# A change to a kernel

A Trainium2 kernel in raw Bass. Each change is traced through the code before it is run; then its result is given, and at the end why.

## The inputs

From the reference program:

~~~python
D_MODEL = 1024
BATCH = 1
SEQ = 256
DEPTH = 1
N_MIXERS = 2
MLSTM_HEADS = 4
MLSTM_DK = 128
MLSTM_DV = D_MODEL // MLSTM_HEADS
MLSTM_CHUNK = 128
QK_WIDTH = MLSTM_HEADS * MLSTM_DK
V_WIDTH = MLSTM_HEADS * MLSTM_DV
N_GATE_COLS = 4 * MLSTM_HEADS
MLSTM_IN_WIDTH = 2 * QK_WIDTH + 2 * V_WIDTH + N_GATE_COLS
FORGET_BIAS = 3.0
POOL_WINDOWS = (2, 4, 8, 16)
POOL_GROUPS = len(POOL_WINDOWS)
POOL_GROUP_WIDTH = D_MODEL // POOL_GROUPS
D_FF = 4 * D_MODEL
PLE_DIM = 256
N_MLSTM_LAYERS = (DEPTH + N_MIXERS - 1) // N_MIXERS
N_POOL_LAYERS = DEPTH // N_MIXERS
EPS = 1e-6
CHUNK = 64
Q_BLOCK = 128
FOX_HEADS = 8
FOX_HEAD_DIM = 64
FOX_WIDTH = FOX_HEADS * FOX_HEAD_DIM
RWKV_HEADS = 8
RWKV_HEAD_DIM = 64
RWKV_WIDTH = RWKV_HEADS * RWKV_HEAD_DIM
W_LORA = 64
A_LORA = 64
G_LORA = 128
GN_EPS = 64e-5
PEER_HEADS = 8
PEER_N_KEYS = 128
PEER_N_EXPERTS = PEER_N_KEYS * PEER_N_KEYS
PEER_HALF = 128
PEER_TOPK = 16
PEER_TOKEN_BLOCK = 128
DN_ALPHA = (2 * DEPTH) ** 0.25
LN_EPS = 1e-5
def setup_inputs(seed=0):
    out = dict(first_inputs(seed))
    for name, value in second_inputs(seed + 1).items():
        if name != "x":
            out[name + "_2"] = value
    return out
def setup_inputs(seed=0):
    import zlib
    import numpy as np
    out = dict(_drawn_inputs(seed))
    spreads = {}
    factors = {'norm_ple': 5.877,
     'ple_gate_b': 26.945,
     'fox_f_bias_2': 38.144,
     'rwkv_w2_2': 8.0,
     'rwkv_k_k_2': 37.732,
     'rwkv_k_a_2': 3.901,
     'rwkv_ln_g_2': 4.872,
     'rwkv_ln_b_2': 33.527,
     'ln1_b_2': 3.963,
     'ln2_b_2': 5.682}
    for name, (base, spread) in spreads.items():
        noise = np.random.default_rng([zlib.crc32(name.encode()), seed]).standard_normal(out[name].shape)
        drawn = base * np.exp(spread * noise) if base else spread * noise
        out[name] = __import__('jax').numpy.asarray(drawn.astype(out[name].dtype))
    for name, factor in factors.items():
        out[name] = (out[name] * factor).astype(out[name].dtype)
    return out
~~~

## The kernel

This version passes the check below. Parts that the changes do not touch are left out, as marked.

~~~python
from contextlib import ExitStack
import concourse.bass as bass
from concourse import mybir
ALU = mybir.AluOpType
ACT = mybir.ActivationFunctionType
F32 = mybir.dt.float32
F32R = mybir.dt.float32r
BF16 = mybir.dt.bfloat16
U32 = mybir.dt.uint32
AX_X = mybir.AxisListType.X
P = 128
S = 256
NT = S // P
D = 1024
# ... lines 15 to 29 left out
PH, NK, TOPK = 8, 128, 16
LISTS = 2 * PH
SETS = ((96, 32),)
TS = sum(n for _, n in SETS)
TD = S - TS
STEPS = TS
PICKS = sum(P // n for _, n in SETS)
IJG_AT = 13
HOT_END = NK // 4 - 1
HOT_AT = HOT_END - TD // 16
KEPT = 64
W0, W1 = 54, 4 * HOT_AT - 2
EARLY = 8
DOT_AT = [W1 + 1 - EARLY + k for k in range(EARLY)] + [
    4 + k * 54 // (STEPS - EARLY) for k in range(STEPS - EARLY)]
ADD_AT = [64 + k * 58 // STEPS for k in range(STEPS)]
ROWS = 3 if len(SETS) == 1 else 4
# ... lines 47 to 61 left out
COUNTS = [
    ("qk", 8), ("v", 8), ("o", 8), ("mix_out", 8), ("w1", 32), ("w2", 32), ("ple", 2), ("ple_gate", 8),
    ("rwkv", RW_CHUNKS), ("fox_qk", 8), ("fox_v", 4), ("gates", 16), ("p_fox", 4), ("p_rwkv", 4), ("w_o", 8),
    ("keys", 2), ("peer_q", 16), ("u", NK), ("v_table", NK),
# ... lines 66 to 101 left out
def bass_blocks(nc, weights, x_in, p_in, vec_in, rows_in, gate_w_in, lora_in, mb_in, fb_in, out, rest_dram, x2_dram, u_rows):
    with ExitStack() as ctx:
        base = 16512
        slab = ctx.enter_context(nc.sbuf_tensor("slab", [P, 53208], F32))
        def at(name, shape, dt, offset):
            return nc.alloc_sbuf_tensor_at(name, shape, dt, offset=base + offset)
# ... lines 108 to 113 left out
        C0 = 73984
        iota_f = at("iota_f", [P, P], F32, C0)
        ST = at("ST", [P, P], F32, C0 + 512)
        ident = at("ident", [P, P], F32, C0 + 1024)
        vec = at("vec", [P, N_VEC], F32, C0 + 1536)
        RB = at("RB", [P, S], F32, C0 + 2048)
        IT = at("IT", [P, TD], F32, C0 + 3072 + 4 * TD)
        JT = at("JT", [P, TD], F32, C0 + 3072 + 8 * TD)
        GH = at("GH", [P, TD], F32R, C0 + 3072 + 12 * TD)
        GQ = at("GQ", [P, TD], F32, C0 + 3072 + 0 * TD)
        SPARSE = C0 + 3072 + 16 * TD
# ... lines 125 to 131 left out
        fbias = at("fbias", [FH, 1], F32, C0 + 7232)
        mbias = at("mbias", [MH, 4], F32, C0 + 7264)
        eps_c = at("eps_c", [P, 4], F32, C0 + 7296)
# ... lines 135 to 187 left out
        fr = at("fr", [FH, 3, S], F32, C0 + 4160)
# ... lines 189 to 207 left out
        GL = at("GL", [P, NPAIR, NCH], F32, C0 + 7328)
# ... lines 209 to 212 left out
        inv = {k: at(f"inv_{k}", [P, NCH * NPAIR, CH_T], F32, v) for k, v in INV_AT.items()}
        inv["X"] = MINV
        UNITS = NCH * NPAIR // 2
        HU = UNITS // 2
        def product_of(half, h2, crossed):
            rows = slice(64 * (h2 ^ crossed), 64 * (h2 ^ crossed) + 64)
            return PS[rows, 2 * half + h2, 0:HU * CH_T]
        def units_of(half, crossed):
            return slice(UNITS * half + HU * crossed, UNITS * half + HU * crossed + HU)
        VZ = at("VZ", [P, NPAIR, NCH, 2, CH_T], F32, A0 + 8192)
        ZS = at("ZS", [P, NPAIR, RN], F32, A0 + 45056)
        S2 = at("S2", [P, NPAIR, P], F32, A0 + 47104)
        YT = at("YT", [P, 4, S], F32, A0 + 90112)
        YC = at("YC", [P, 4, S], F32, A0 + 94208)
        LG1 = at("LG1", [P, D], F32, A0 + 24576)
        LB1 = at("LB1", [P, D], F32, A0 + 28672)
        HS = at("HS", [P, NK, TD], F32, A0)
        R0 = A0 + 65536
        QH = at("QH", [P, 4, S], F32R, R0)
        QL = at("QL", [P, 4, S], F32R, R0 + 4096)
        KK = at("KK", [P, 2, 2, D], F32R, R0 + 16384)
        SC = at("SC", [P, NT, LISTS, NK], F32, R0 + 32768)
        cand = at("cand", [P, PH, TOPK, TOPK], F32, R0 + 49152)
        rest_q = at("rest_q", [P, 2, S], F32, R0 + 8192)
        tv = at("tv", [P, LISTS, TOPK], F32, R0)
        ti = at("ti", [P, LISTS, TOPK], U32, R0 + 1024)
        tif = at("tif", [P, LISTS, TOPK], F32, R0 + 2048)
        bv = at("bv", [P, NT, PH, TOPK], F32, R0 + 9216)
        be = at("be", [P, NT, PH, TOPK], F32, R0 + 10240)
        bp = at("bp", [P, PH, TOPK], U32, R0 + 3584)
        bai = at("bai", [P, PH, TOPK], U32, R0 + 4096)
        bbi = at("bbi", [P, PH, TOPK], U32, R0 + 4608)
# ... lines 245 to 251 stand in the diff
        LATE = A0 + NK * TD * 4
# ... lines 253 to 258 stand in the diff
        dense_y = at("dense_y", [P, KC, S], F32, A0 + 32768)
        y_low = at("y_low", [P, 2, TD], F32, A0 + 40960)
        parked_rest = [stage, at("stage_odd", [P, 2, NK - KEPT, 8], F32, A0)]
        unit = at("unit", [P, P], F32, C0 + 1024)
        group_sum = at("group_sum", [P, len(SETS), P], F32, C0 + 1536)
        PS = ctx.enter_context(nc.psum_tensor("PS", [P, 8, 512], F32))
        iota_ps = PS[:, 3, S:S + P]
        found = PS[:, 4:8, :].rearrange("p b n -> p (b n)")
        sems = {}
        def sem(name):
            name = LATER[name][0] if name in LATER else name
            if name not in sems:
                sems[name] = ctx.enter_context(nc.semaphore(name))
            return sems[name]
        def late_at(name, value):
            return value + LATER[name][1]
        w_landed = [sem(f"w_landed{i}") for i in range(RING)]
        w_hi, w_lo, w_used = sem("w_hi"), sem("w_lo"), sem("w_used")
        def col(name, c):
            k = VEC[name] + c
            return vec[:, k:k + 1]
        def four(bank):
            return PS[:, bank:bank + 2, :].rearrange("p b (a s) -> p (b a) s", a=2)
        def tile_pair(t, b):
            return PS[:, 4 - 4 * t + b, 0:S].rearrange("p (c s) -> p c s", c=2)
        def chunked(x):
            return x.rearrange("p c (n t) -> p (c n) t", t=CH_T)
        def part(x, k):
            return x[:, :, :, k, :].rearrange("p q c t -> p (q c) t")
        def w1_bank(m):
            return (4, 5, 2, 3)[m % 4]
        def second_bank(i):
            return 0 if i == 2 else 4 + i % 3
# ... lines 292 to 301 left out
        def made(c, part_):
            b = 4 + 2 * (c % 2)
            return PS[:, b:b + 2, :].rearrange("p b (a l j) -> p l j (b a)", a=2, l=2)[:, part_]
        def at_token(x, t):
            return x[:, t:t + 1] if isinstance(t, int) else x[:, bass.ds(t, 1)]
# ... lines 307 to 331 left out
        def _(pool):
            made = sem("pool_made")
            count = [0]
            def link(ins):
                count[0] += 1
                ins.then_inc(made, 1)
                pool.wait_ge(made, count[0])
# ... lines 339 to 342 left out
            keep(ident[:, :], [[-1, P]], 0, 1, ALU.is_equal)
            nc.gpsimd.memset(eps_c[:, 1:2], GN_EPS).then_inc(sem("consts_ready"), 1)
            link(nc.gpsimd.memset(plain(sel4[:, :, :]), 1.0))
            keep(sel4[0:32, :, :], [[-1, MH], [0, P]], 0, 1, ALU.is_equal)
            keep(sel4[32:32 + MH, :, :], [[-1, MH], [0, P]], 0, 1, ALU.is_equal)
# ... lines 348 to 360 left out
            keep(sel8[0:64, :, :], [[-1, FH], [0, P]], 0, 1, ALU.is_equal)
            keep(sel8[64:64 + FH, :, :], [[-1, FH], [0, P]], 0, 1, ALU.is_equal)
# ... lines 363 to 371 left out
            link(nc.gpsimd.memset(blk_ones[64:128, 64:128], 1.0))
            link(nc.gpsimd.memset(blk16[:, :], 1.0))
            for half in range(2):
                v = blk16[64 * half:64 * half + 64, :]
                keep(v, [[-BLK, 64 // BLK], [0, BLK]], 0, 1, ALU.is_ge)
                keep(v, [[BLK, 64 // BLK], [0, BLK]], BLK - 1, -1, ALU.is_ge)
            link(nc.gpsimd.memset(head_of[:, :, :], 1.0))
            keep(head_of[:, :, :], [[2 * RN, NPAIR], [-RN, RH]], 0, 1, ALU.is_ge)
            keep(head_of[:, :, :], [[-2 * RN, NPAIR], [RN, RH]], RN - 1, -1, ALU.is_ge)
            link(nc.gpsimd.memset(resets[:, :], 1.0))
            link(nc.gpsimd.memset(resets[:, :].rearrange("p (c t) -> p c t", t=CH_T)[:, :, 0:1], 0.0))
            nc.gpsimd.iota(iota_f[:, :], [[1, P]], base=0, channel_multiplier=0,
                           allow_small_or_imprecise_dtypes=True).then_inc(sem("consts_ready"), 1)
            keys = FIRST["keys"] // RING
            with pool.Fori(early, keys) as i:
                for slot in range(RING):
                    split_low(i * RING + slot, slot)
            for n in range(keys * RING, (keys + 1) * RING):
                pool.wait_ge(w_hi, n + 1)
                nc.gpsimd.tensor_tensor(low_of(n), RAW[:, n % RING, :], plain(high_of(n)), ALU.subtract).then_inc(w_lo, 1)
            full = FIRST["v_table"] // RING
            U0, V0 = FIRST["u"], FIRST["v_table"]
            assert (U0 + W0) % RING == 0 and (U0 + W1) % RING == 0
            with pool.Fori(keys + 1, (U0 + W0) // RING) as i:
                for slot in range(RING):
                    split_low(i * RING + slot, slot)
            value_rows = weights.rearrange("n p d -> (n p) d")
            def gather(n):
                if n >= ROWS:
                    pool.wait_ge(sem("row_added"), late_at("row_added", n - ROWS + 1))
                table, k = (u_rows, n) if n < STEPS else (value_rows, n - STEPS)
                nc.gpsimd.indirect_dma_start(
                    out=gathered[:, n % ROWS, :], out_offset=None, in_=table,
# ... lines 405 to 411 stand in the diff
                for slot in range(RING):
                    split_low(i * RING + slot, slot)
            for n in range(full * RING, FIRST["v_table"]):
                split_low(n, n % RING)
            pool.wait_ge(w_used, V0)
            link(nc.gpsimd.memset(unit[:, :], 1.0))
            keep(unit[:, :], [[-1, P]], 0, 1, ALU.is_equal)
            link(nc.gpsimd.memset(group_sum[:, :, :], 0.0))
            for s, (first, n) in enumerate(SETS):
# ... lines 421 to 427 stand in the diff
                    nc.gpsimd.memset(dense_y[:, :, TD:S], 0.0).then_inc(sem("units_ready"), 1)
        @block.scalar
        def _(act):
            A = nc.scalar.activation
            feed_at = [0]
            def split_high(n, slot, used=None):
                act.wait_ge(w_landed[slot], landed_value(n))
                if used is not None:
                    act.wait_ge(w_used, used)
                nc.scalar.copy(high_of(n), RAW[:, slot, :]).then_inc(w_hi, 1)
            def landed_value(n):
                return 16 * (n // RING + 1)
            def feed(last):
                while feed_at[0] <= min(last + RING - 1, N_ITEMS - 1):
                    n = feed_at[0]
                    keys = FIRST["keys"] <= n < FIRST["keys"] + 2
                    split_high(n, n % RING, n + 1 - RING if n >= RING and not keys else None)
                    feed_at[0] += 1
            def used(n):
                feed(n)
                act.wait_ge(w_used, n + 1)
            act.dma_start(vec[:, :], vec_in).then_inc(sem("vec_landed"), 16)
            act.dma_start(gw[:, :, :], gate_w_in).then_inc(sem("gw_landed"), 16)
            act.dma_start(mbias[:, :], mb_in).then_inc(sem("gw_landed"), 16)
            act.dma_start(fbias[:, :], fb_in).then_inc(sem("gw_landed"), 16)
            def root(src, dst, msem):
                act.wait_ge(sem("ms_ready"), msem)
                A(dst, src, ACT.Sqrt).then_inc(sem("sq_ready"), 1)
            def root_table():
                A(ST[:, 127:128], ST[:, 127:128], ACT.Sqrt)
            def sumsq(r, g, tile_ready):
                k = slice(g * 512, (g + 1) * 512)
                for t in range(NT):
# ... lines 461 to 498 left out
            for rows, r in ((brow, 1), (nfin, 0)):
                act.dma_start(rows[:, :], rows_in[r:r + 1, :].broadcast_to([P, D])).then_inc(sem("params_landed"), 16)
# ... lines 501 to 761 left out
            act.dma_start(LG1[:, :], rows_in[2:3, :].broadcast_to([P, D])).then_inc(sem("ln_landed"), 16)
            act.dma_start(LB1[:, :], rows_in[3:4, :].broadcast_to([P, D])).then_inc(sem("ln_landed"), 16)
# ... lines 764 to 783 left out
            def tile_high(t, pairs):
                tokens = slice(t * P, (t + 1) * P)
                for b in pairs:
                    act.wait_ge(sem("tr_ready"), 4 * (T_X2 + t) + b + 1)
                    nc.scalar.copy(XH[:, 2 * b:2 * b + 2, tokens], tile_pair(t, b)).then_inc(
# ... lines 789 to 809 left out
            nc.scalar.copy(iota_ps, iota_f[:, :]).then_inc(sem("iota_out"), 1)
# ... lines 811 to 813 left out
            def u_evac(i, half):
                act.wait_ge(w_used, U0 + 4 * i + 2 * half + 2)
                A(HS[:, bass.ds(4 * i + 2 * half, 2), :], PS[:, half, :].rearrange("p (j s) -> p j s", j=2)[:, :, 0:TD],
                  ACT.Gelu).then_inc(sem("u_bank_free"), 1)
            def park(i, b):
                act.wait_ge(sem("gated"), 4 * i + (2 * b + 2))
                block_ = 2 * i + b
                act.dma_start(rest_dram[bass.ds(block_, 1)].rearrange("a p n -> p (a n)"),
                              stage[:, b, :, :].rearrange("p j a -> p (j a)")).then_inc(sem(f"parked{b}"), 16)
            def rest_high(i, c, first=False):
                act.wait_ge(sem("hot_used"), 8 * i + (2 * c + 2))
                if c % 2 == 0 and not first:
                    act.wait_ge(sem(f"parked{c // 2}"), 16 * i)
                nc.scalar.copy(stage[:, c // 2, :, 4 * (c % 2):4 * (c % 2) + 4],
                               made(c, 0)[:, KEPT:NK]).then_inc(sem("rest_high"), 1)
# ... lines 829 to 864 left out
            for first, n in SETS:
                for g in range(P // n):
                    act.dma_start(chosen[n * g:n * g + n, :, picked:picked + n],
                                  found_late[first:first + n, :, n * g:n * g + n]).then_inc(sem("chosen_landed"), 16)
                picked += n
            act.wait_ge(sem("x2_stored"), 16)
            for s, (first, n) in enumerate(SETS):
                for g in range(P // n):
                    act.dma_start(x_late[s][n * g:n * g + n, :], x2_dram[first:first + n, D:2 * D]).then_inc(
                        sem("chosen_landed"), 16)
            nc.scalar.copy(IT[:, :], PS[:, 2, 0:TD])
            nc.scalar.copy(JT[:, :], PS[:, 2, S:S + TD])
            nc.scalar.copy(GH[:, :], PS[:, 3, 0:TD]).then_inc(sem("ijgT_ready"), 1)
            with act.Fori(IJG_AT, HOT_AT) as i:
                u_body(i)
            u_body(HOT_AT, parks=0)
            with act.Fori(HOT_AT + 1, HOT_END) as i:
                u_body(i, parks=1)
            rest_high(TD // 16 - 1, 3)
            V0 = FIRST["v_table"]
            def value_high(j):
                slot = (V0 + j) % RING
                act.wait_ge(w_landed[slot], 16 * ((V0 + j) // RING + 1))
                act.wait_ge(w_used, V0 + j + 1 - RING)
                nc.scalar.copy(WH[:, slot, :], RAW[:, slot, :]).then_inc(w_hi, 1)
            def c_high(j):
                if j >= RING:
                    act.wait_ge(w_used, V0 + j + 1 - RING)
                nc.scalar.copy(CHL[j % RING][:, 0, :], HS[:, j, 0:TD]).then_inc(sem("ch_ready"), 1)
            def fetch(r):
                act.dma_start(parked_rest[r % 2][:, :, :, :].rearrange("p b j a -> p b (j a)"),
                              rest_dram[2 * r:2 * r + 2].rearrange("b p n -> p b n")).then_inc(sem(f"fetched{r % 2}"), 16)
            last_u = NK // 4 - 1
            assert HOT_END == last_u
            value_high(0)
# ... lines 900 to 906 stand in the diff
            u_evac(last_u, 1)
            value_high(3)
            for j in range(2, 4):
                c_high(j)
            for b in range(2):
                act.wait_ge(sem(f"parked{b}"), 16 * (TD // 16))
            fetch(0)
            for j in range(RING, NK):
                value_high(j)
                if j == KEPT:
                    act.wait_ge(sem("rest_gated"), TD // 16)
                c_high(j)
                if j == 8:
                    fetch(1)
                r = (j - 9) // 4
                if j >= 9 and j % 4 == 1 and r + 2 < TD // 16:
                    act.wait_ge(sem("rest_gated"), r + 1)
                    fetch(r + 2)
                if j == 61:
                    act.wait_ge(sem("row_added"), late_at("row_added", STEPS))
                    A(h_s[:, :], dots[:, :], ACT.Gelu).then_inc(sem("late_hidden"), 1)
                if j == 44:
                    act.wait_ge(w_used, V0 + 40)
                    act.wait_ge(sem("x2_stored"), 16)
                    act.dma_start(LG2[:, :], rows_in[4:5, :].broadcast_to([P, D])).then_inc(sem("ln_landed"), 16)
                    act.dma_start(LB2[:, :], rows_in[5:6, :].broadcast_to([P, D])).then_inc(sem("ln_landed"), 16)
                    act.dma_start(HY[:, :, :].rearrange("p t d -> p (t d)"), x2_dram).then_inc(sem("x2_back"), 16)
            for ch in range(KC):
                act.wait_ge(sem("chunk_done"), late_at("chunk_done", ch + 1))
                if ch >= 2:
                    act.wait_ge(sem("chunk_summed"), late_at("chunk_summed", ch - 1))
                nc.scalar.copy(y_low[:, ch % 2, :], PS[:, ch, TD:2 * TD]).then_inc(sem("y_low_ready"), 1)
            layer_norm(1, 11)
        @block.tensor
        def _(pe):
            mm = nc.tensor.matmul
# ... lines 943 to 952 left out
            def roots_as_row(r, bank):
                pe.wait_ge(sem("rs_ready"), r + 1)
                for t in range(NT):
                    k = 16 + 2 * r + t
                    last = mm(PS[:, bank, t * P:(t + 1) * P], ST[:, k:k + 1].broadcast_to([P, P]), ident[:, :],
# ... lines 958 to 961 left out
            def split(pairs, dst, start, stop):
                for k, (a, b) in enumerate(pairs):
                    last = mm(dst, a, b, start=start and k == 0, stop=stop and k == len(pairs) - 1)
# ... lines 965 to 995 left out
            def item_w(n, bank, chunks=range(KC), ready=None):
                pe.wait_ge(w_lo, n + 1)
                both = PS[:, bank, :].rearrange("p (a s) -> p a s", a=2)
                for k in chunks:
# ... lines 1000 to 1002 left out
                    mm(both, wh, XHL[:, :, k, :], start=(k == 0), stop=False)
                    last = mm(PS[:, bank, 0:S], wl, XH[:, k, :], start=False, stop=(k == KC - 1))
# ... lines 1005 to 1025 left out
            def gate_rows(m):
# ... lines 1027 to 1029 left out
                if m == 3:
                    wait("grow_ready", 1)
                    for c in range(4):
                        last = mm(PS[0:MH, 1 + c // 2, (c % 2) * S:(c % 2 + 1) * S], ident[0:16, 4 * c:4 * c + 4],
# ... lines 1034 to 1062 left out
            def scores(h):
                wait("sm_ready", 2 * h - 2)
                for sb in range(NT):
                    last = mm(PS[:, 4 + h % 2, sb * S:(sb + 1) * S], qkT[:, MH + h, sb * P:(sb + 1) * P],
# ... lines 1067 to 1071 left out
                mm(PS[:, 6 + h % 2, :], sel4[:, h, :], GRS[:, :, :], start=True, stop=True).then_inc(sem("mb_mm"), 1)
            def numerators(e):
# ... lines 1074 to 1077 left out
                for t in range(NT):
                    sources = range(0, t + 1) if d == 0 else range(t, NT)
                    for sb in sources:
                        last = mm(PS[:, t, 0:MDV + 1], SM[:, e % 2, sb, t * P:(t + 1) * P],
# ... lines 1082 to 1148 left out
            def decay_and_rate():
# ... lines 1150 to 1152 left out
                for c in range(4):
                    mm(four(0)[:, c, :], lora[0:64, 0, c * P:(c + 1) * P], LT[0:64, 0, :], start=True, stop=True)
                    last = mm(four(2)[:, c, :], lora[64:128, 0, c * P:(c + 1) * P], LT[64:128, 0, :], start=True,
                              stop=True)
                last.then_inc(sem("lora_mm"), 1)
            def key_sums():
                wait("kksq_ready", 4)
                wait("consts_ready", 3)
                for c in range(NPAIR):
                    last = mm(PS[0:RH, 7, 0:S], head_of[:, c, :], kk2[:, c, :], start=(c == 0), stop=(c == NPAIR - 1))
                last.then_inc(sem("norm_mm"), 1)
            def key_norms(half):
                wait("rn_ready", 1)
                wait("nk_ready", half)
                for c in range(2):
                    q = 2 * half + c
                    for h2 in range(2):
                        last = mm(PS[64 * h2:64 * h2 + 64, 7, c * S:(c + 1) * S], plain(sel8[0:FH, 2 * q + h2, 0:64]), rn8[:, :],
# ... lines 1171 to 1189 left out
            def r_scores(c):
                wait("pk_ready", c)
                for q in range(NPAIR):
                    for h2 in range(2):
                        rows = slice(64 * h2, 64 * h2 + 64)
                        last = mm(PS[:, 2 + h2, q * P:(q + 1) * P], BK[rows, q, c, :, :].rearrange("p a t -> p (a t)"),
                                  CR[rows, q, c, :, :].rearrange("p a t -> p (a t)"), start=True, stop=True)
                last.then_inc(sem("sc_mm"), 1)
            for m in range(8):
                if m == 6:
                    wait("bonp_ready", 1)
                    for b in range(2):
                        last = mm(PS[:, b, :], blk_ones[:, :], BP[:, 2 * b:2 * b + 2, :], start=True, stop=True)
# ... lines 1203 to 1215 left out
            for c in range(4):
                last = mm(four(0)[:, c, :], lora[:, 1, c * P:(c + 1) * P], LT[:, 1, :], start=True, stop=True)
# ... lines 1218 to 1239 left out
            def f_scores(h):
                b = 64 * (h % 2)
                wait("fnorm_ready", h)
                for t in range(NT):
                    n = (t + 1) * P
                    dst = PS[:, score_bank(h), t * P:t * P + n]
                    mm(dst, fqk[b:b + 64, h // 2, t * P:(t + 1) * P], fqk[b:b + 64, 4 + h // 2, 0:n], start=(t == 0),
                       stop=False, skip_group_check=True)
                mm(PS[:, score_bank(h), 0:384], sel8[:, h, :], frs[:, :], start=False, stop=True,
# ... lines 1249 to 1255 left out
            def f_values(c):
# ... lines 1257 to 1259 left out
                for t in range(NT):
                    for sb in range(t + 1):
                        k = 0 if t == 0 else 1 + sb
                        for h2 in range(2):
                            h = 2 * c + h2
                            last = mm(PS[64 * h2:64 * h2 + 64, 5, (c % 2) * S + t * P:(c % 2) * S + (t + 1) * P],
# ... lines 1266 to 1268 left out
            def inverse_step(k, half):
# ... lines 1270 to 1277 left out
                for u in range(HU):
                    for crossed in range(2):
                        unit = UNITS * half + HU * crossed + u
                        for h2 in range(2):
                            rows = slice(64 * h2, 64 * h2 + 64)
                            right = eye[rows, :] if b == "I" else inv[b][rows, unit, :]
                            last = mm(product_of(half, h2, crossed)[:, u * CH_T:(u + 1) * CH_T],
# ... lines 1285 to 1297 left out
            def state_in(c):
                wait("s_ready", c)
                for q in range(NPAIR):
                    for h2 in range(2):
                        rows = slice(64 * h2, 64 * h2 + 64)
                        dst = PS[rows, 0, q * 64:(q + 1) * 64]
                        if c:
                            mm(dst, CR[:, q, c, 0, :], S2[:, q, rows], start=True, stop=True)
                        last = mm(dst, PK[:, c, h2, q, 0:64], UV[:, c, q, rows], start=(c == 0), stop=True,
                                  skip_group_check=True)
                last.then_inc(sem("z_mm"), 1)
            def solve(c):
                wait("zs_ready", c + 1)
                wait("yt_ready", c)
                for q in range(NPAIR):
                    for h2 in range(2):
                        rows = slice(64 * h2, 64 * h2 + 64)
                        last = mm(PS[rows, h2, S + q * 64:S + (q + 1) * 64], MINV[rows, c * NPAIR + q, :],
                                  ZS[rows, q, :], start=True, stop=True)
                last.then_inc(sem("u_mm"), 1)
            def state_out(c):
                wait("u_ready", c + 1)
                if c < NCH - 1:
                    for q in range(NPAIR):
                        last = mm(PS[:, 2, q * P:(q + 1) * P], BKT[:, c, q, :], UV[:, c, q, :], start=True, stop=True)
                    last.then_inc(sem("su_mm"), 1)
                if c:
                    for q in range(NPAIR):
                        mm(PS[:, 1, q * 64:(q + 1) * 64], S2[:, q, :], CR[:, q, c, 1, :], start=(q == 0), stop=True,
                           skip_group_check=True)
                for q in range(NPAIR):
                    for h2 in range(2):
                        rows = slice(64 * h2, 64 * h2 + 64)
                        last = mm(PS[rows, 1, q * 64:(q + 1) * 64], UV[:, c, q, rows], PK[:, c, h2, q, 64:128],
# ... lines 1332 to 1334 left out
            for h in range(FH):
# ... lines 1336 to 1347 left out
                if h == FH - 1:
                    wait("yt_ready", NCH)
                    for b in range(2):
                        mm(PS[:, b, :], blk_ones[:, :], YT[:, 2 * b:2 * b + 2, :], start=True, stop=True).then_inc(
# ... lines 1352 to 1365 left out
            for b in range(2):
                wait("ysq_ready", b + 1)
                mm(PS[:, 2 + b, :], blk_ones[:, :], T[0][:, 2 * b:2 * b + 2, :], start=True, stop=True).then_inc(
# ... lines 1369 to 1404 left out
                    if t == NT - 1:
                        last.then_inc(w_used, 1 if j < 7 else 3)
                if t == 0:
                    last.then_inc(sem("tile_done"), 1)
            for t in range(NT):
                for c in range(KC):
                    wait("x2_ready", 2 * t + c // 4 + 1)
                    last = tp(tile_pair(t, c // 2)[:, c % 2, :], H[:, t, c * P:(c + 1) * P], ident[:, :])
                    if c % 2:
                        last.then_inc(sem("tr_ready"), 1)
            def list_scores(l):
                pe.wait_ge(w_lo, FIRST["keys"] + 2)
                wait("ql_ready", l + 1)
                wait("list_out", l - 3)
                keys = KK[:, :, l // 8, l % 8 * NK:l % 8 * NK + NK]
                for t in range(NT):
                    h, lo = QH[:, l % 4, t * P:(t + 1) * P], QL[:, l % 4, t * P:(t + 1) * P]
                    dst = PS[:, l % 4, t * 2 * NK:(t + 1) * 2 * NK]
                    mm(dst.rearrange("p (a k) -> p a k", a=2), h, keys, start=True, stop=False)
                    last = mm(dst[:, 0:NK], lo, keys[:, 0, :], start=False, stop=True)
                last.then_inc(sem("sc_mm"), 1)
            for m in range(LISTS):
                wait("ql_ready", m - 3)
                item_w(FIRST["peer_q"] + m, 4 + m % 4,
                       ready=(lambda k: wait("xl_ready", KC * T_X2 + 4 + k // 2 + 1)) if m == 0 else None)
                if m:
                    list_scores(m - 1)
            U0 = FIRST["u"]
            def gates_of(i, c, first=False):
                if not first:
                    pe.wait_ge(sem("gated"), 4 * i + (c - 1))
                elif c >= 2:
                    pe.wait_ge(sem("gated"), c - 1)
# ... lines 1438 to 1444 stand in the diff
                if isinstance(i, int) and i == HOT_AT:
                    if c:
                        gates_of(0, c - 1, first=True)
                elif c:
                    gates_of(i - HOT_AT, c - 1)
                else:
                    gates_of(i - (HOT_AT + 1), 3)
            def u_body(i, gates=range(0)):
                for c in range(4):
                    slot = (U0 + c) % RING
                    if c % 2 == 0:
                        pe.wait_ge(sem("u_bank_free"), 2 * i + (c // 2 - 1)) if not isinstance(i, int) or i else wait("list_out", LISTS - 3 + c // 2)
                    pe.wait_ge(w_lo, 4 * i + (U0 + c + 1))
                    for k in range(KC):
                        if k == KC // 2 and c in gates:
                            gates_behind(i, c)
                        wh, wl = WH[:, slot, k * P:(k + 1) * P], WL[:, slot, k * P:(k + 1) * P]
                        last = split([(wh, XH[:, k, 0:TD]), (wh, XL[:, k, 0:TD]), (wl, XH[:, k, 0:TD])],
                                     PS[:, c // 2, (c % 2) * S:(c % 2) * S + TD], k == 0, k == KC - 1)
                    last.then_inc(w_used, 1)
                    if isinstance(i, int) and (i, c) == (0, 0):
                        list_scores(LISTS - 1)
            u_body(0)
            with pe.Fori(1, IJG_AT) as i:
                u_body(i)
            wait("ijg_ready", late_at("ijg_ready", 1))
            for a in range(3):
                for t in range(NT):
                    k = a * S + t * P
                    last = tp(PS[:, 2 + a // 2, (a % 2) * S + t * P:(a % 2) * S + (t + 1) * P], ijg[:, t, a, :],
                              ident[:, :])
            last.then_inc(sem("ijg_mm"), 1)
            with pe.Fori(IJG_AT, HOT_AT) as i:
# ... lines 1478 to 1486 left out
            def v_chunk(c, ch, start=False, stop=False):
                slot = (V0 + c) % RING
                wh, wl = WH[:, slot, ch * P:(ch + 1) * P], WL[:, slot, ch * P:(ch + 1) * P]
                mm(PS[:, ch, 0:2 * TD], wh, CHL[c][:, :, :].rearrange("p a t -> p (a t)"), start=start, stop=False)
                return mm(PS[:, ch, 0:TD], wl, CHL[c][:, 0, :], start=False, stop=stop)
# ... lines 1492 to 1494 left out
            wait("u_bank_free", NK // 2)
# ... lines 1496 to 1503 left out
            with pe.Fori(1, NK // 4 - 1) as i:
# ... lines 1505 to 1509 left out
            item_ready(NK // 4 - 1, 0)
# ... lines 1511 to 1513 left out
            for c in range(1, RING):
                item_ready(NK // 4 - 1, c)
            def back(ch):
# ... lines 1517 to 1520 left out
                second_tile = mm(PS[:, 2 * g + 1, k], dense_y[:, ch, P:S], unit[:, :], start=(ch % 4 == 0), stop=False)
                if ch == KC - 1:
                    first_tile.then_inc(sem("tile_done"), 1)
            def sparse_back(g):
                wait("row_added", late_at("row_added", 2 * STEPS))
                for s in range(len(SETS)):
                    last = mm(PS[:, 2 * g + 1, :], group_sum[:, s, :], sparse_y[s][:, g * 512:(g + 1) * 512],
                              start=False, stop=(s == len(SETS) - 1))
# ... lines 1529 to 1540 left out
        def _(dve):
# ... lines 1542 to 1695 left out
            def add_to_h(at_, per_group, alpha=None, half=None, bank=lambda g: 2 * (g % 2), groups=range(2)):
                for g in groups:
                    used(at_ + per_group * (g + 1) - 1)
                    for t in range(NT):
# ... lines 1700 to 1703 left out
                        else:
                            sums = ST[:, 80 + 2 * g + t:81 + 2 * g + t]
                            last = V.scalar_tensor_tensor(H[:, t, k], H[:, t, k], alpha[:, t:t + 1], src, ALU.mult, ALU.add,
                                                          accum_out=sums)
# ... lines 1708 to 1843 left out
            def masked_rwkv(c):
# ... lines 1845 to 1848 left out
                for h2 in range(2):
                    rows = slice(64 * h2, 64 * h2 + 64)
                    made = PS[rows, 2 + h2, :].rearrange("p (q n) -> p q n", n=P)
                    for name, mask in (("P0", neg_diag), ("NO", neg_off)):
                        V.tensor_tensor(inv[name][rows, units, :], made[:, :, 0:CH_T],
                                        mask[rows, :].unsqueeze(1).broadcast_to([64, NPAIR, CH_T]),
                                        ALU.mult).then_inc(sem("inv_parts"), 1)
                V.tensor_tensor(PK[:, c, :, :, :].rearrange("p h q n -> p (h q) n"),
                                PS[:, 2:4, :].rearrange("p h (q n) -> p (h q) n", n=P),
                                mask_r[:, :].unsqueeze(1).broadcast_to([P, 2 * NPAIR, P]),
                                ALU.mult).then_inc(sem("pk_ready"), 1)
            def inverse_inputs(half):
                wait("inv_parts", 8 * half + 8)
                units = slice(UNITS * half, UNITS * half + UNITS)
                V.tensor_tensor(MINV[:, units, :], inv["P0"][:, units, :],
                                eye[:, :].unsqueeze(1).broadcast_to([P, UNITS, CH_T]), ALU.add).then_inc(sem("inv_in"), 1)
# ... lines 1865 to 1945 left out
            def next_state(c):
                wait("su_mm", c + 1)
                sums = PS[:, 2, :].rearrange("p (q n) -> p q n", n=P)
                if c:
                    link(V.tensor_tensor(sums, S2[:, :, :], sums, ALU.add))
                    wait("y_mm", c + 1)
                for q in range(NPAIR):
                    last = V.scalar_tensor_tensor(S2[:, q, :], sums[:, q, :], GL[:, q, c:c + 1], blk_ones[:, :],
# ... lines 1954 to 2034 left out
            def tile_low(t):
                tokens = slice(t * P, (t + 1) * P)
                for b in range(4):
                    wait("xh_ready", 8 * T_X2 + 4 * t + b + 1)
                    V.scalar_tensor_tensor(XL[:, 2 * b:2 * b + 2, tokens], tile_pair(t, b), 1.0,
                                           plain(XH[:, 2 * b:2 * b + 2, tokens]), ALU.mult,
# ... lines 2041 to 2065 left out
            for t in range(NT):
# ... lines 2067 to 2078 left out
                best(lambda l: SC[:, t, l, :], lambda l: tv[:, l, :], lambda l: ti[:, l, :], LISTS, NK)
                V.tensor_copy(tif[:, :, :], ti[:, :, :])
                pair = tv[:, :, :].rearrange("p (h two) k -> p h two k", two=2)
                shape = [P, PH, TOPK, TOPK]
                link(V.tensor_tensor(cand[:, :, :, :], pair[:, :, 0, :].unsqueeze(3).broadcast_to(shape),
                                     pair[:, :, 1, :].unsqueeze(2).broadcast_to(shape), ALU.add))
# ... lines 2085 to 2091 left out
                for which, place in ((0, baf), (1, bbf)):
                    flat3 = found.rearrange("p (s a) -> p s a", a=TOPK)
                    by_head = found.rearrange("p (h k a) -> p h k a", h=PH, k=TOPK)
                    wait("iota_out", 1)
                    link(V.tensor_tensor(flat3, iota_ps[:, 0:TOPK].unsqueeze(1).broadcast_to([P, P, TOPK]),
                                         place[:, :, :].rearrange("p h k -> p (h k)").unsqueeze(2).broadcast_to(
                                             [P, P, TOPK]), ALU.is_equal))
                    link(V.tensor_tensor(by_head, by_head,
                                         keys[:, :, which, :].unsqueeze(2).broadcast_to(shape), ALU.mult))
                    link(V.tensor_reduce(ijg[:, t, which, :], flat3, AX_X, ALU.add))
                last = V.tensor_tensor(be[:, t], bv[:, t], bv[:, t, :, 0:1].broadcast_to([P, PH, TOPK]), ALU.subtract)
            last.then_inc(sem("bv_ready"), 1)
            wait("bexp_ready", late_at("bexp_ready", 1))
            both = be[:, :, :, :].rearrange("p t h k -> p (t h) k")
            link(V.tensor_reduce(ST[:, 112:128], both, AX_X, ALU.add))
            link(V.reciprocal(ST[:, 112:128], ST[:, 112:128]))
            for t in range(NT):
                last = V.tensor_tensor(ijg[:, t, 2, :].rearrange("p (h k) -> p h k", h=PH), be[:, t],
                                       ST[:, 112 + 8 * t:120 + 8 * t].unsqueeze(2).broadcast_to([P, PH, TOPK]),
                                       ALU.mult)
            last.then_inc(sem("ijg_ready"), 1)
            wait("ijg_ready", late_at("ijg_ready", 1))
            wait("x2_stored", 16)
            late = slice(64, P)
            link(V.scalar_tensor_tensor(expert[late, :], ijg[late, NT - 1, 1, :], float(NK), ijg[late, NT - 1, 0, :],
                                        ALU.mult, ALU.add))
            V.tensor_scalar(found_late[late, 0, :], expert[late, :], 0.0, None, ALU.add)
            V.tensor_scalar(found_late[late, 1, :], expert[late, :], float(FIRST["v_table"] * P), None, ALU.add)
            V.tensor_copy(gate_late[late, :], ijg[late, NT - 1, 2, :]).then_inc(sem("sparse_ready"), 1)
            def tokens(t, n):
                return slice(t, t + n) if isinstance(t, int) else bass.ds(t, n)
            def one_hots(i, c, first=False):
                for g in range(2):
# ... lines 2125 to 2140 stand in the diff
                sums = PS[:, 2, 2 * NK * (c % 2):2 * NK * (c % 2) + 4 * KEPT].rearrange("p (j a) -> p j a", a=4)
# ... lines 2142 to 2150 stand in the diff
                V.tensor_tensor(hs, hs, parked_rest[r % 2][:, :, :, :].rearrange("p b j a -> p j b a"),
                                ALU.mult).then_inc(sem("rest_gated"), 1)
            def c_low(j):
                dve.wait_ge(sem("ch_ready"), j + 1)
                V.tensor_tensor(CHL[j % RING][:, 1, :], HS[:, j, 0:TD], plain(CHL[j % RING][:, 0, :]),
                                ALU.subtract).then_inc(sem("cl_ready"), 1)
            def set_of(k):
                return 0 if k < SETS[0][1] else 1
            def dot(k):
                wait(f"row_landed{k % ROWS}", 16 * (k // ROWS + 1))
                V.scalar_tensor_tensor(gathered[:, k % ROWS, :], gathered[:, k % ROWS, :], 1.0, x_late[set_of(k)][:, :],
                                       ALU.mult, ALU.mult, accum_out=dots[:, k:k + 1]).then_inc(sem("row_added"), 1)
            def add_row(k):
                n, y = STEPS + k, sparse_y[set_of(k)]
                if k == 0:
                    wait("late_hidden", late_at("late_hidden", 1))
                    link(V.tensor_tensor(h_s[:, :], h_s[:, :], gate_s, ALU.mult))
                wait(f"row_landed{n % ROWS}", 16 * (n // ROWS + 1))
                wait("row_added", late_at("row_added", n))
                if k in (0, SETS[0][1]):
                    V.tensor_scalar(y[:, :], gathered[:, n % ROWS, :], h_s[:, k:k + 1], None, ALU.mult).then_inc(
                        sem("row_added"), 1)
                else:
                    V.scalar_tensor_tensor(y[:, :], gathered[:, n % ROWS, :], h_s[:, k:k + 1], y[:, :],
                                           ALU.mult, ALU.add).then_inc(sem("row_added"), 1)
            def quotients():
                wait("ijgT_ready", late_at("ijgT_ready", 1))
                link(V.tensor_scalar(GQ[:, :], plain(GH[:, :]), 1e-30, None, ALU.max))
                link(V.reciprocal(GQ[:, :], GQ[:, :]))
                link(V.tensor_tensor(PS[:, 3, 0:TD], PS[:, 3, 0:TD], plain(GH[:, :]), ALU.subtract))
                link(V.tensor_tensor(GQ[:, :], GQ[:, :], PS[:, 3, 0:TD], ALU.mult))
            U0 = FIRST["u"]
            dve.wait_ge(w_lo, U0 + W0)
            for j in range(W0, W1):
# ... lines 2185 to 2190 left out
                for k in range(EARLY):
# ... lines 2192 to 2200 left out
            with dve.Fori(1, TD // 16) as i:
# ... lines 2202 to 2206 left out
            gate(TD // 16 - 1, 3)
# ... lines 2208 to 2214 left out
            for j in range(NK):
                value_low(j)
                c_low(j)
                if j == RING - 1:
                    wait("u_bank_free", NK // 2)
                if rests < TD // 16 and j % 4 == 1 and j > 4:
                    rest_block(rests)
                    rests += 1
                for k in range(EARLY, STEPS):
                    if DOT_AT[k] == j:
                        dot(k)
                for k in range(STEPS):
                    if ADD_AT[k] == j:
                        add_row(k)
            assert rests == TD // 16
            for ch in range(KC):
                wait("y_low_ready", late_at("y_low_ready", ch + 1))
                V.tensor_tensor(dense_y[:, ch, 0:TD], PS[:, ch, 0:TD], y_low[:, ch % 2, :], ALU.add).then_inc(
# ... lines 2233 to 2237 left out
def kernel(**inputs):
# ... lines 2239 to 2242 left out
    def form_a(w):
        k, n = w.shape
# ... lines 2245 to 2251 left out
    parts = {
# ... lines 2253 to 2268 left out
        "keys": a["peer_sub_keys_2"][0].reshape(2, PH, NK, P).transpose(0, 3, 1, 2).reshape(2, P, D),
        "u": a["peer_u_2"][0].reshape(NK, NK, KC, P).transpose(1, 3, 2, 0).reshape(NK, P, D),
        "v_table": a["peer_v_2"][0].reshape(NK, NK, D).transpose(1, 0, 2),
    }
    for name, n in COUNTS:
        assert parts[name].shape == (n, P, D), name
# ... lines 2275 to 2279 left out
    arrays = {
# ... lines 2281 to 2290 left out
        "u_rows": a["peer_u_2"][0].reshape(NK, NK, D).transpose(1, 0, 2).reshape(NK * P, D),
# ... lines 2292 to 2294 left out
    args = [nc.dram_tensor(k, v.shape, mybir.dt.from_np(v.dtype), kind="ExternalInput").ap() for k, v in arrays.items()]
    out = nc.dram_tensor("y", (S, D), F32, kind="ExternalOutput").ap()
    rest = nc.dram_tensor("gates_rest", (TD // 8, P, (NK - KEPT) * 8), F32, kind="Internal").ap()
    x2 = nc.dram_tensor("x2", (P, NT * D), F32, kind="Internal").ap()
    bass_blocks(nc, *args[:-1], out, rest, x2, args[-1])
    r = run_bass_kernel_spmd(nc, [arrays], core_ids=[0])
    return r.results[0]["y"].reshape(1, S, D)
~~~

## The check

Each version is built for the chip and then run in the instruction-level simulator with its race detector on. The run must end, and the outputs must be finite and agree with the reference within bounds. A version can fail by a data race, a semaphore race, a deadlock, NaN or inf, wrong values, a read of memory that it has not written, or a refusal by the build. The simulator fills memory that was never written with NaN and refuses most reads of bytes that still belong to an earlier tile. The race detector takes semaphore waits and drains, with what follows from them, as order. Queue order serves between TensorE's matmuls and transposes, except in the row-tile case below; on another engine it does not order a compute instruction's write after an earlier compute instruction's read, whatever the distance. It also counts as data races, when nothing orders them, two engines on one PSUM bank and 32-partition quadrant, reads included; two matmuls from different row tiles of one tiling mode into one bank and quadrant; and two Pool instructions in which different Q7 cores both read or both write the same 16 partitions, the cores being counted from each operand's start partition. A wait on an engine's compute instruction covers its earlier compute instructions. Most reads of SBUF or PSUM bytes last written under another tensor's name are refused, padding included.

## Change 1, to the kernel above

~~~diff
--- before.py
+++ after.py
@@ -245,7 +245,6 @@
         baf = at("baf", [P, PH, TOPK], F32, R0 + 5120)
         bbf = at("bbf", [P, PH, TOPK], F32, R0 + 5632)
         ijg = at("ijg", [P, NT, 3, P], F32, R0 + 6144)
-        hot_i = at("hot_i", [P, 2, 2, P], F32R, C0 + 1024)
         hot_j = at("hot_j", [P, 2, 2, 2, NK], F32R, 0)
         stage = at("stage", [P, 2, NK - KEPT, 8], F32, 4096)
         CHL = [at(f"CHL{k}", [P, 2, TD], F32R, v) for k, v in enumerate((C0 + 3072, C0 + 3072 + 8 * TD, 0, 8 * TD))]
@@ -253,6 +252,8 @@
         x_late = [at(f"x_late{k}", [P, D], F32, LATE + 4 * D * k) for k in range(len(SETS))]
         sparse_y = [at(f"sparse_y{k}", [P, D], F32, LATE + 4 * D * k) for k in range(len(SETS))]
         gathered = at("gathered", [P, ROWS, D], F32, LATE + 4 * D * len(SETS))
+        hot_i = [at("hot_i_even", [P, 4, P], F32R, C0 + 1024),
+                 at("hot_i_odd", [P, 4, P], F32R, LATE + 4 * D * (len(SETS) + ROWS - 1))]
         HY = at("HY", [P, NT, D], F32, A0 + 16384)
         LG2 = at("LG2", [P, D], F32, A0 + 24576)
         LB2 = at("LB2", [P, D], F32, A0 + 28672)
@@ -405,7 +406,7 @@
                     in_offset=bass.IndirectOffsetOnAxis(ap=chosen[:, n // STEPS, k:k + 1], axis=0)).then_inc(
                         sem(f"row_landed{n % ROWS}"), 16)
             pool.wait_ge(sem("chosen_landed"), late_at("chosen_landed", 16 * 2 * PICKS))
-            for n in range(EARLY + ROWS):
+            for n in range(EARLY + ROWS - 1):
                 gather(n)
             pool.wait_ge(w_lo, U0 + W1)
             with pool.Fori((U0 + W1) // RING, full) as i:
@@ -421,7 +422,7 @@
                 sums = group_sum[:, s, first:first + n]
                 for g in range(P // n):
                     link(nc.gpsimd.tensor_tensor(sums, sums, unit[:, g * n:g * n + n], ALU.add))
-            for n in range(EARLY + ROWS, 2 * STEPS):
+            for n in range(EARLY + ROWS - 1, 2 * STEPS):
                 gather(n)
                 if n == STEPS + ROWS:
                     pool.wait_ge(w_used, V0 + 50)
@@ -900,7 +901,7 @@
             value_high(1)
             u_evac(last_u, 0)
             park(TD // 16 - 1, 1)
-            act.wait_ge(sem("gated"), TD // 4)
+            act.wait_ge(sem("gated"), TD // 4 + 1)
             value_high(2)
             for j in range(2):
                 c_high(j)
@@ -1438,7 +1439,7 @@
                 for g in range(2):
                     pe.wait_ge(sem("hot_low"), 8 * i + (2 * c + g + 1))
                     for a in range(2):
-                        last = mm(PS[:, 4 + 2 * (c % 2) + g, a * 2 * NK:(a + 1) * 2 * NK], hot_i[:, g, a, :],
+                        last = mm(PS[:, 4 + 2 * (c % 2) + g, a * 2 * NK:(a + 1) * 2 * NK], hot_i[c % 2][:, 2 * g + a, :],
                                   hot_j[:, g, a, :, :], start=True, stop=True)
                     last.then_inc(sem("hot_used"), 1)
             def gates_behind(i, c):
@@ -2125,16 +2126,16 @@
                     if not first:
                         dve.wait_ge(sem("hot_used"), 8 * i + (2 * c + g - 1))
                     t = 16 * i + (4 * c + 2 * g)
-                    shape = [P, 2, NK]
-                    V.tensor_tensor(hot_i[:, g, :, :], iota_ps.unsqueeze(1).broadcast_to(shape),
-                                    IT[:, tokens(t, 2)].unsqueeze(2).broadcast_to(shape), ALU.is_equal)
+                    if g == 0:
+                        shape = [P, 4, NK]
+                        V.tensor_tensor(hot_i[c % 2][:, :, :], iota_ps.unsqueeze(1).broadcast_to(shape),
+                                        IT[:, tokens(t, 4)].unsqueeze(2).broadcast_to(shape), ALU.is_equal)
                     for a in range(2):
                         last = V.tensor_scalar(hot_j[:, g, a, 0, :], iota_ps, at_token(JT, t + a),
                                                at_token(plain(GH), t + a), ALU.is_equal, ALU.mult)
                     last.then_inc(sem("hot_ready"), 1)
             def gate(i, c, first=False):
                 dve.wait_ge(sem("hot_used"), 8 * i + (2 * c + 2))
-                hs = HS[:, 0:KEPT, tokens(16 * i + 4 * c, 4)]
                 kept, parked = slice(0, KEPT), slice(KEPT, NK)
                 dve.wait_ge(sem("rest_high"), 4 * i + (c + 1))
                 b = 4 + 2 * (c % 2)
@@ -2142,9 +2143,13 @@
                 V.tensor_reduce(sums, PS[:, b:b + 2, :].rearrange(
                     "p b (a l j) -> p j (b a) l", a=2, l=2)[:, kept], AX_X, ALU.add).then_inc(sem("sums_ready"), 1)
                 rest = stage[:, c // 2, :, 4 * (c % 2):4 * (c % 2) + 4]
-                V.tensor_tensor(rest, rest, made(c, 1)[:, parked], ALU.add)
-                dve.wait_ge(sem("sums_ready"), 4 * i + (c + 1))
-                V.tensor_tensor(hs, hs, sums, ALU.mult).then_inc(sem("gated"), 1)
+                V.tensor_tensor(rest, rest, made(c, 1)[:, parked], ALU.add).then_inc(sem("gated"), 1)
+                if c % 2:
+                    dve.wait_ge(sem("sums_ready"), 4 * i + (c + 1))
+                    hs = HS[:, 0:KEPT, tokens(16 * i + 4 * (c - 1), 8)].rearrange("p j (b a) -> p j b a", b=2)
+                    last = V.tensor_tensor(hs, hs, PS[:, 2, :].rearrange("p (b j a) -> p j b a", b=2, a=4), ALU.mult)
+                    if isinstance(i, int) and (i, c) == (TD // 16 - 1, 3):
+                        last.then_inc(sem("gated"), 1)
             def rest_block(r):
                 wait(f"fetched{r % 2}", 16 * (r // 2 + 1))
                 hs = HS[:, KEPT:NK, 16 * r:16 * r + 16].rearrange("p j (b a) -> p j b a", b=2)
~~~

### Trace

1. Hunks in order.
   - The single `hot_i` [P,2,2,P] at C0+1024 is removed.
   - A two-element list `hot_i` is added: `hot_i_even` [P,4,P] at C0+1024 and `hot_i_odd` [P,4,P] at LATE+4·D·(len(SETS)+ROWS−1).
   - The early gathers on Pool end at EARLY+ROWS−1 instead of EARLY+ROWS, and the late gathers start there.
   - ACT's wait before the first `c_high` becomes `gated` ≥ TD//4+1.
   - PE reads `hot_i[c % 2][:, 2 * g + a, :]`.
   - DVE writes four tokens of `hot_i` in one instruction, at g == 0.
   - In `gate`, the rest addition now increments `gated`. The product with HS runs only for odd c, over eight tokens, reading all of PSUM bank 2. The very last product gives one extra increment.

2. Constants. SETS has one entry, so TS=32, TD=224, STEPS=32, ROWS=3 and EARLY=8. HOT_END=31, HOT_AT=31−14=17, W0=54, W1=66. There are TD//16=14 blocks of four groups, so 56 groups.

3. Even buffer. 4·128·4 = 2048 bytes cover C0+1024 to C0+3072, the same bytes as the old `hot_i`. Can DVE overwrite it while PE still reads it? The write for group c waits `hot_used` ≥ 8i+2c−1 unless it is the first. The previous even user is group c−2, whose last increment is number 8i+2c−2. The wait covers it. For c=2, i=0 the wait is 3, and group 0 finishes at 2. The odd buffer works alike: c=3 waits for 5, and group 1 finishes at 4. The reuse among hot groups closes.

4. Shapes. The destination is [P,4,NK], the iota is broadcast to the same shape, and IT is sliced over four tokens from 16i+4c. The last slice starts at 16·13+12=220 and ends at 224, inside IT. PE's index 2g+a runs 0..3 and matches the tokens t = 16i+4c+2g+a. The output is F32R as before. The `last` of g=0 follows the hot_i write on DVE, so `hot_ready` still covers it, and g=1 needs no further write.

5. Count of `gated`. The rest addition gives 56 increments, and the product at (13,3) gives number 57. The printed call is `gate(TD // 16 - 1, 3)` with Python integers, so the isinstance test holds. ACT waits for 56+1=57, so `c_high` sees the final product. `park(13,1)` waits 4·13+4=56, which the last rest addition provides. PE's wait 4i+(c−1) protects banks 4+2(c%2) and the next one; the reduction and the rest addition of group c−2 have both read them by that increment. That closes.

6. Bank 2 layout. The sums of an even group take columns 0..255 and those of an odd group 256..511, each as (j,a) with j=64, a=4. The product views 512 columns as (b j a) with b=2, giving j=64, and HS over eight tokens splits into b=2, a=4. Values match. At odd c the wait `sums_ready` ≥ 4i+c+1 covers both reductions.

7. Can the reduction of group 2 overwrite columns 0..255 before group 1's product has read them? The product of c=1 no longer increments anything, and the `gated` increment now stands before it. Group 2's reduction waits `hot_used` and `rest_high`; these cover the product only if a DVE instruction issued after it fed `hot_ready`. The interleaving of `one_hots` and `gate` is in left-out lines, so this remains a possible write-after-read race, not a shown one.

8. Odd buffer bytes. The offset is LATE+4096·(1+3−1)=LATE+12288, length 2048. `gathered` starts at LATE+4096, with rows of 4096 bytes: row 0 from LATE+4096, row 1 from LATE+8192, row 2 from LATE+12288. So `hot_i_odd` is the first half of gathered row 2. `x_late` ends at LATE+4096 and is untouched.

9. Is row 2 idle while the hot groups run? Early gathers are now n=0..9. Their rows are n%3: n=2,5,8 use row 2, n=9 uses row 0. The removed early gather is n=10, which is 10%3=1, row 1. Gather 8 therefore still goes to row 2 early. Its only condition is `row_added` ≥ 8−3+1=6, met by dots 0..5.

10. Who consumes gather 8? The early dots are k in range(EARLY), 0..7. `dot(8)` is in the value loop, `for k in range(EARLY, STEPS): if DOT_AT[k] == j`, with DOT_AT[8]=4, so at j=4 after all hot groups. It waits `row_landed2` ≥ 16·(2+1)=48 and reads `gathered[:, 2, :]`. Between dot 5 and dot 8 row 2 has to hold or receive gather 8.

11. What orders the first `hot_i_odd` write at c=1? The printed `one_hots` waits only for `hot_used`, which PE increments, and the printed early dots wait for gathers up to number 7. `row_landed2` for dot 5 needs 32, not 48. The Trainium skill's DMA page states that only the full completion increment of a DMA says its data landed. An earlier gather's completion, such as that of gather 7, does not serve as one for gather 8. Thus DMA 8's write to LATE+12288..14335 and DVE's write of `hot_i_odd` have no shown order.

12. Could a schedule rescue it? If gather 8 lands first, the hot writes destroy half of its row, and `dot(8)` reads bytes last written as `hot_i_odd`. If it lands later, it overwrites one-hots that PE reads. No schedule gives both uses their data. Gather 11, the next user of row 2, is behind Pool's `w_used` ≥ V0 wait and is not the first trouble.

13. Weighing. The overlap in step 9 is certain from the printed constants; step 7 is an additional possible race. The name clash at `dot(8)` comes much later than the unordered writes at the first odd hot group, where the detector should object. The forecast is a data race between the indirect DMA of gather 8 and the DVE write of `hot_i_odd`.

Verdict before the run: it fails with a data race (chance of passing: 4 in 100).

### Result

The version failed with a data race.

~~~text
RaceCondition: Single-core race (core 0)
WRITE(hot_i_odd_193) without proper synchronization with prior op WRITE(gathered_191) that updates row_landed2 to 48, but this WRITE only waited on row_landed2 >= 32. The prior op is SDMA packets on SWDGE queue 0 (qPoolDynamic) engines 0,1,2,3,4,5,6,7,8,9,10,11,12,13,14,15 (#8 on engine 0).
Prior Instruction I-473 :  PL DMACopy out=[dt.float32@gathered_191_set+2048:[[3072, 128], [1, 1024]]] in=[dt.float32@u_rows_set:[[1024, 16384], [1, 1024]], dt.uint32@chosen_63_set+8:[[96, 128], [1, 1]], R[Pool_last_index_471]] queue=qPoolDynamic mode=Copy oob_is_err=True cce_op=AluOpType.bypass single_packet=False ant_dge_precooked=False  update:S[row_landed2]+=16
Current Instruction I-10444 : DVE TensorTensor wait:S[hot_used]>=1 out=[dt.float32r@hot_i_odd_193_set:[[512, 128], [1, 512]]] in=[dt.float32@PS_set+1792:[[4096, 128], [0, 4], [1, 128]], dt.float32@IT_59_set+4:[[224, 128], [1, 4], [0, 128]]] op=AluOpType.is_equal 
~~~

## Trying a fix

Steps 8 to 11 found it: I-473 is gather 8, whose increment takes `row_landed2` to 48; I-10444 is the first `hot_i_odd` write, ordered only behind 32, dot 5's gather. With gathers 0 to 9 early, row 1 is the vacant row. Step 7's unguarded bank 2 reuse is mended too.

~~~diff
--- before.py
+++ after.py
@@ -254,5 +254,5 @@
         gathered = at("gathered", [P, ROWS, D], F32, LATE + 4 * D * len(SETS))
         hot_i = [at("hot_i_even", [P, 4, P], F32R, C0 + 1024),
-                 at("hot_i_odd", [P, 4, P], F32R, LATE + 4 * D * (len(SETS) + ROWS - 1))]
+                 at("hot_i_odd", [P, 4, P], F32R, LATE + 4 * D * (len(SETS) + (EARLY + ROWS - 1) % ROWS))]
         HY = at("HY", [P, NT, D], F32, A0 + 16384)
         LG2 = at("LG2", [P, D], F32, A0 + 24576)
@@ -2151,4 +2151,7 @@
                     if isinstance(i, int) and (i, c) == (TD // 16 - 1, 3):
                         last.then_inc(sem("gated"), 1)
+                    else:
+                        last.then_inc(sem("pair_gated"), 1)
+                        dve.wait_ge(sem("pair_gated"), 2 * i + (c // 2 + 1))
             def rest_block(r):
                 wait(f"fetched{r % 2}", 16 * (r // 2 + 1))
~~~

The offset becomes row 1: gather 7 is read by `dot(7)`, likely before the first one-hots, and gather 10 follows Pool's `w_used` ≥ V0, after the last hot matmul. The new semaphore counts 27 products, at 2i+1 and 2i+2, so each later reduction follows them; the last keeps `gated` = 57. The risk is the left-out placement of `dot(7)`, whose row access must precede the `hot_ready` that `hot_used` ≥ 1 covers. Chance of passing: 82 in 100.

The patched version passed the check.

The pass confirms the move to row 1, which cures the reported race; the patched version was not run on a chip. No run tested the `pair_gated` hunk alone, and "unguarded bank 2 reuse" and the early place of `dot(7)` are guesses at left-out lines. Only reductions of even c need that wait; placed behind the product, it also holds DVE's later one-hots. The early `gated` increment stays.

## Why change 1 failed

The check's rule decides: between a DMA and a DVE instruction, only waits, drains and what follows from them give order. On a chip, the Trainium skill's page "DMA: Bandwidth & Descriptors" says that only the full completion increment means the data has landed. Before the change, `hot_i` lay at C0+1024, outside `gathered`, and the wait in `dot(8)` was enough for row 2.

A chip could be harmed too (not run): a landed gather 8 loses half its row to the one-hots, and one that lands during the hot groups can spoil them.

The trace in hindsight. The forecast of the trace was right. Steps 8 to 11 decided it and hold.

Step 12 is false in "No schedule gives both uses their data": a gather 8 that landed after PE's last read of `hot_i_odd` and before `dot(8)` would serve both, though nothing enforces it.

Step 7 rested on left-out lines, and no run settles its doubt. The patched version removes the possible hazard: the product of each odd c but the last raises `pair_gated`, and DVE waits for it at once, before the next reduction. `gated` still comes from the rest additions and from the last product, so ACT's wait of 57 remains right.

To carry over. When a new buffer is laid over one slot of a DMA ring, list slot by slot which transfers are already issued and which have been consumed before the first write; shortening the prefetch by one frees the slot of the removed transfer (here 10 % 3 = 1), not necessarily the last slot, and only from the use of its previous transfer until its next transfer, which must be held back until the buffer's last read.
